# A change to a kernel

A Trainium2 kernel in Tile. Each change is traced through the code before it is run; then its result is given, and at the end why.

## The inputs

From the reference program:

~~~python
D_MODEL = 1024
BATCH = 1
SEQ = 512
DEPTH = 1
GRID_W = 64
CTX_LEN = 256
EPS = 1e-6
N_MOD = 6
SGU_WIDTH = 1024
SGU_CHUNK = 128
SGU_GROUPS = 8
SGU_GROUP_DIM = SGU_WIDTH // SGU_GROUPS
GLA_HEADS = 4
GLA_KEY_DIM = D_MODEL // 2
GLA_VAL_DIM = D_MODEL
GLA_HEAD_K = GLA_KEY_DIM // GLA_HEADS
GLA_HEAD_V = GLA_VAL_DIM // GLA_HEADS
GLA_RANK = 16
GLA_GATE_NORMALIZER = 16.0
GLA_CHUNK = 64
D_FF = 2816
CONV_K = 3
IN_SPLITS = (SGU_WIDTH, SGU_WIDTH, GLA_KEY_DIM, GLA_VAL_DIM, D_MODEL, D_MODEL, GLA_KEY_DIM, GLA_VAL_DIM, 2 * GLA_RANK)
D_IN = sum(IN_SPLITS)
OFF_KVG = sum(IN_SPLITS[:6])
kernel_name = "hybrid_sgu_gla_convglu_prefix_dit"
_drawn_inputs = setup_inputs
def setup_inputs(seed: int = 0) -> dict:
    key = jax.random.key(seed)
    ks = jax.random.split(key, 32)
    def nrm(k, shape, scale):
        return jax.random.normal(k, shape, jnp.float32) * scale
    def gain(k, shape):
        return 1.0 + nrm(k, shape, 0.1)
    D = D_MODEL
    return {
        "x": nrm(ks[0], (BATCH, SEQ, D), 1.0),
        "c": nrm(ks[1], (BATCH, D), 1.0),
        "ctx": nrm(ks[2], (BATCH, CTX_LEN, D), 1.0),
        "c_ctx": nrm(ks[3], (D,), 1.0),
        "w_ada": nrm(ks[4], (DEPTH, D, N_MOD * D), 0.5 * D ** -0.5),
        "b_ada": nrm(ks[5], (DEPTH, N_MOD * D), 0.01),
        "norm1_g": gain(ks[6], (DEPTH, D)),
        "norm2_g": gain(ks[7], (DEPTH, D)),
        "w_in": nrm(ks[8], (DEPTH, D, D_IN), D ** -0.5),
        "sgu_ln_g": gain(ks[9], (DEPTH, SGU_WIDTH)),
        "sgu_ln_b": nrm(ks[10], (DEPTH, SGU_WIDTH), 0.01),
        "sgu_w": nrm(ks[11], (DEPTH, SGU_GROUPS, SGU_CHUNK, SGU_CHUNK), 0.5 * SGU_CHUNK ** -0.5),
        "sgu_b": gain(ks[12], (DEPTH, SGU_GROUPS, SGU_CHUNK)),
        "gla_w2": nrm(ks[13], (DEPTH, 2, GLA_RANK, GLA_KEY_DIM), GLA_RANK ** -0.5),
        "gla_b2": nrm(ks[14], (DEPTH, 2, GLA_KEY_DIM), 0.1),
        "gla_norm_g": gain(ks[15], (DEPTH, GLA_VAL_DIM)),
        "w_br_a": nrm(ks[16], (DEPTH, SGU_WIDTH, D), SGU_WIDTH ** -0.5),
        "w_br_b": nrm(ks[17], (DEPTH, GLA_VAL_DIM, D), GLA_VAL_DIM ** -0.5),
        "w_o": nrm(ks[18], (DEPTH, D, D), D ** -0.5),
        "ffn_w_up": nrm(ks[19], (DEPTH, D, 2 * D_FF), D ** -0.5),
        "ffn_conv_w": nrm(ks[20], (DEPTH, CONV_K, CONV_K, D_FF), 1.0 / CONV_K),
        "ffn_conv_b": nrm(ks[21], (DEPTH, D_FF), 0.01),
        "ffn_w_down": nrm(ks[22], (DEPTH, D_FF, D), D_FF ** -0.5),
        "final_norm_g": gain(ks[23], (D,)),
    }
def setup_inputs(seed=0):
    import zlib
    import numpy as np
    out = dict(_drawn_inputs(seed))
    spreads = {}
    factors = {'ctx': 4.032,
     'c_ctx': 6.136,
     'b_ada': 5.034,
     'sgu_ln_g': 8.0,
     'sgu_ln_b': 64.0,
     'sgu_b': 4.652,
     'gla_w2': 2.708,
     'gla_b2': 8.0,
     'gla_norm_g': 5.028,
     'ffn_conv_b': 31.983}
    for name, (base, spread) in spreads.items():
        noise = np.random.default_rng([zlib.crc32(name.encode()), seed]).standard_normal(out[name].shape)
        drawn = base * np.exp(spread * noise) if base else spread * noise
        out[name] = __import__('jax').numpy.asarray(drawn.astype(out[name].dtype))
    for name, factor in factors.items():
        out[name] = (out[name] * factor).astype(out[name].dtype)
    return out
~~~

## The kernel

This version passes the check below. Parts that the changes do not touch are left out, as marked.

~~~python
from contextlib import ExitStack
import concourse.bass as bass
import concourse.tile as tile
from concourse import mybir
from concourse.masks import make_identity
from concourse._compat import with_exitstack
F32 = mybir.dt.float32
F32R = mybir.dt.float32r
BF16 = mybir.dt.bfloat16
U32 = mybir.dt.uint32
AF = mybir.ActivationFunctionType
ALU = mybir.AluOpType
AX = mybir.AxisListType
P = 128
D = 1024
S = 512
LC = 256
KT = 8
NH = 4
FF = 2816
FT = 22
GW = 64
EPS = 1e-6
O_U, O_VS, O_Q, O_R, O_GA, O_GB, O_K, O_V, O_LR = 0, 1024, 2048, 2560, 3584, 4608, 5632, 6144, 7168
HEAP = 43
LATE = 26
AHEAD = 4
HALF = (2, 2, 2, 2, 2, 1)
BLOCKS = len(HALF)
ENDS = 4
LEAD = 5
EARLY = 8
SUMS0 = 90
ADA2 = 7
DENSE = 10
SHSC = 6
WT = (1, 1)
RAW = 5
# ... lines 39 to 45 left out
):
    nc = tc.nc
    V, A, G, T = nc.vector, nc.scalar, nc.gpsimd, nc.tensor
    cp = stack.enter_context(tc.tile_pool(name="cp", bufs=1))
    wp = stack.enter_context(tc.tile_pool(name="wp", bufs=5))
    hp = stack.enter_context(tc.tile_pool(name="hp", bufs=HEAP))
    lp = stack.enter_context(tc.tile_pool(name="lp", bufs=LATE))
    sp = stack.enter_context(tc.tile_pool(name="sp", bufs=8))
    pm = stack.enter_context(tc.tile_pool(name="pm", bufs=4, space=bass.MemoryType.PSUM))
    pg = stack.enter_context(tc.tile_pool(name="pg", bufs=4, space=bass.MemoryType.PSUM))
    dp = stack.enter_context(tc.tile_pool(name="dp", bufs=1, space=bass.MemoryType.DRAM))
    cnt = [0]
    def nm(s):
        cnt[0] += 1
        return f"{s}_{cnt[0]}"
    def heap(shape, dt=F32, s="h"):
        return hp.tile(shape, dt, tag="h", name=nm(s))
    def late(shape, dt=F32, s="l"):
        return lp.tile(shape, dt, tag="l", name=nm(s))
    def small(n, s="s"):
        return sp.tile([P, n], F32, tag=f"sm{n}", name=nm(s))
    def mm():
        return pm.tile([P, 512], F32, tag="mm", name=nm("mm"))
    def gl():
        return pg.tile([P, 512], F32, tag="gl", name=nm("gl"))
    def const(shape, s, dt=F32):
        return cp.tile(shape, dt, tag=s, name=s)
    dma = nc.sync.dma_start
    def traced():
        return nc.cur_bb.bb.instructions
    def in_order(start, *engines):
        last = {}
        for i in traced()[start:]:
            e = i.engine
            if e in engines:
                if e in last:
                    tc.add_manual_dep(i, last[e], mybir.DependencyInfo(
                        mybir.DependencyClass.NoSync, mybir.DependencyReason.DATA), reason="in_order")
                last[e] = i.name
    ident = const([P, P], "ident")
# ... lines 86 to 105 left out
    def tok_load(ap, n, pool):
        tiles = []
        for t in range(n):
            pair = [pool([P, 512], s="xin") for _ in range(2)]
            for hf in range(2):
                dma(pair[hf], ap[t * P:(t + 1) * P, hf * 512:(hf + 1) * 512])
            tiles.append(pair)
        return tiles
    START = len(traced())
    xin = tok_load(x[0], 4, heap)
    specs = []
    def w_cols(w, c0, n=P, k0=0, kn=KT):
        specs.append((w[k0 * P:(k0 + kn) * P, c0:c0 + n].rearrange("(k p) c -> p k c", p=P), kn, n))
# ... lines 119 to 127 left out
    R_AT = len(specs)
# ... lines 129 to 135 left out
    def quarters(w, c0):
        return lambda b, row, col: w[(4 * b + 2 * row) * P:(4 * b + 2 * row + 2) * P,
                                     c0 + col * 512:c0 + (col + 1) * 512]
    def sum_tiles(blocks):
        return [[dp.tile([2 * P, 576], F32, name=nm("sum"))[:, :512] for _ in range(4)] for _ in range(blocks)]
    def w_block(ap, kn=2):
        specs.append((ap.rearrange("(k p) c -> p k c", p=P), kn, 512))
    def quarter(b, row, col):
        r0 = (4 * b + HALF[b] * row) * P
        return ffn_w_down[0][r0:r0 + HALF[b] * P, col * 512:(col + 1) * 512]
    sums = [[dp.tile([n * P, 576], F32, name=nm("sum"))[:, :512] for _ in range(4)] for n in HALF]
# ... lines 147 to 166 left out
    def sums_build(quarter, sums):
        for step in (((0, (0, 1)), (1, (1, 1)), (2, (1, 0)), (3, (0, 1))), ((0, (0, 0)), (3, (1, 1))),
                     ((1, 0),), ((2, 1),)):
            for b in range(len(sums)):
                for dst, src in step:
                    ap = quarter(b, *src) if isinstance(src, tuple) else sums[b][src]
                    after = next(z for z in reversed(traced()) if z.engine == T.engine)
                    start = len(traced())
                    if len(step) == 4:
                        G.dma_start(sums[b][dst], ap)
                    else:
                        G.dma_start(sums[b][dst], ap, accum_op=ALU.add)
                    for i in traced()[start:]:
                        if i.engine == G.engine:
                            tc.add_manual_dep(i, after.name, mybir.DependencyInfo(
                                mybir.DependencyClass.Sync, mybir.DependencyReason.SCHED_ONLY), reason="sums_build")
                    yield
    def gate_sums():
        for z in gate_weights:
            yield from sums_build(*z)
# ... lines 187 to 189 left out
    def stream_load(upto):
        while pos[0] < min(upto, len(specs)):
            i = pos[0]
            ap, kn, n = specs[i]
            raw = wp.tile([P, max(kn, 1024 // n), n], F32, tag="raw", name=nm("raw"), bufs=RAW)[:, :kn]
            dma(raw, ap)
            raws[i] = raw
            pos[0] += 1
    def stream_split(upto):
        while pos[1] < min(upto, len(specs)):
            i = pos[1]
            stream_load(i + 1)
            _, kn, n = specs[i]
            raw = raws.pop(i)
            wh = wp.tile([P, max(kn, 1024 // n), n], F32R, tag="wh", name=nm("wh"))[:, :kn]
            wl = wp.tile([P, max(kn, 1024 // n), n], F32R, tag="wl", name=nm("wl"))[:, :kn]
            A.copy(wh, raw)
            V.tensor_tensor(wl, raw, wh.bitcast(F32), op=ALU.subtract)
            splits[i] = (wh, wl)
            pos[1] += 1
    def split_parts():
        i = pos[1]
        stream_load(i + 1)
        _, kn, n = specs[i]
        raw = raws.pop(i)
        wh = wp.tile([P, max(kn, 1024 // n), n], F32R, tag="wh", name=nm("wh"))[:, :kn]
        wl = wp.tile([P, max(kn, 1024 // n), n], F32R, tag="wl", name=nm("wl"))[:, :kn]
        A.copy(wh, raw)
        splits[i] = (wh, wl)
        pos[1] += 1
        return lambda: V.tensor_tensor(wl, raw, wh.bitcast(F32), op=ALU.subtract)
    def weights():
        i = pos[2]
        pos[2] += 1
        for at, steps_ in building:
            for _ in range((i >= at and not (at == 1 and i >= R_AT and i % 5 in (1, 3))) + (at <= i < DENSE)):
                next(steps_, None)
        stream_split(i + 2)
        stream_load(i + 1 + AHEAD)
        return splits.pop(i)
    GROUPS = (1, 1, 1, 1, 2, 2)
    NG = len(GROUPS)
    G0 = [sum(GROUPS[:i]) for i in range(NG)]
    fv = [tuple(wp.tile([P, 2, 512], dt, tag=tag, name=nm(tag), **kw)
# ... lines 234 to 239 left out
    for raw in w2r:
        G.memset(raw, 0.0)
    def ada_load(g):
        wa = []
        cg = GROUPS[g] * P
        nk = 512 // cg
        for kp in range(KT // nk):
            for kind in range(2):
                t_ = (heap if g in (3, 4) else late)([P, nk, cg], s="wa")
                c0 = kind * D + G0[g] * P
                dma(t_, w_ada[0, kp * nk * P:(kp + 1) * nk * P, c0:c0 + cg].rearrange("(k p) c -> p k c", p=P))
                wa.append(t_)
        return wa
    first_rows = lambda i, c0, n: wi[2 * i * P:(2 * i + 2) * P, c0:c0 + n].rearrange("(k p) c -> p k c", p=P)
    def v_load(i):
        dma(fv[i][0], first_rows(i, O_V, 512))
    def qk_tile():
        fqk.append((heap([P, 2, 2, P], s="qkraw"), late([P, 2, 2, P], F32R, s="qkh"),
                    late([P, 2, 2, P], F32R, s="qkl")))
    def qk_load(i):
        qk_tile()
        for j, c0 in enumerate((O_Q, O_K)):
            dma(fqk[i][0][:, j], first_rows(i, c0, P))
    def one_load(k):
        for j, c0 in enumerate((O_Q, O_K)):
            dma(fqk[k // 2][0][:, j, k % 2], wi[k * P:(k + 1) * P, c0:c0 + P])
        dma(fv[k // 2][0][:, k % 2], wi[k * P:(k + 1) * P, O_V:O_V + 512])
    def rest_load(after):
        start = len(traced())
        for o, ap in ((0, norm2_g[0]), (8, sgu_ln_g[0]), (16, sgu_ln_b[0]), (24, gla_norm_g[0])):
            G.dma_start(rows_b[o:o + 8, :], r8(ap))
        G.dma_start(rows_b[32:40, :], gla_b2[0].rearrange("d (h p) -> (d h) p", p=P))
        for d in range(2):
            for m in range(3):
                G.dma_start(w2r[d][32 * m + 16 * d:32 * m + 16 * d + 16, :], gla_w2[0, d])
        for i in traced()[start:]:
            if i.engine == G.engine:
                tc.add_manual_dep(i, after.name, mybir.DependencyInfo(
                    mybir.DependencyClass.Sync, mybir.DependencyReason.SCHED_ONLY), reason="rest_load")
# ... lines 279 to 295 left out
    cin = tok_load(ctx[0], 2, late)
    in_order(START, nc.sync.engine)
    def behind_last(f, *engines):
        ends = [max(i for i, z in enumerate(traced()) if z.engine == e.engine) for e in engines]
        f()
        for e, i in zip(engines, ends):
            in_order(i, e.engine)
    bg = []
    def tick(n=1):
        for _ in range(n):
            while bg:
                try:
                    next(bg[0])
                    break
                except StopIteration:
                    bg.pop(0)
    def drain():
        while bg:
            tick()
    def split_act(src, n=512, s="a", lo_pool=heap, hi_pool=heap, eng=None):
        hi = hi_pool([P, n], F32R, s=s + "h")
        lo = lo_pool([P, n], F32R, s=s + "l")
        (eng or V.tensor_copy)(hi, src)
        V.tensor_tensor(lo, src, hi.bitcast(F32), op=ALU.subtract)
        return hi, lo
    def prod_k(ps, w, acts, k, c0, n):
        wh, wl = w
        ah, al = acts[k]
        for i, (a, b) in enumerate(((wh, ah), (wh, al), (wl, ah))):
            T.matmul(ps, a[:, k, :], b[:, c0:c0 + n], start=(k == 0 and i == 0), stop=(k == KT - 1 and i == 2))
    def prod_cm(ps, w, acts, c0=0, n=512):
        for k in range(KT):
            prod_k(ps, w, acts, k, c0, n)
    def prods_cm(pss, ws, acts, c0, n):
        for k in range(KT):
            ah, al = acts[k]
            for ps, (wh, wl) in zip(pss, ws):
                for i, (a, b) in enumerate(((wh, ah), (wh, al), (wl, ah))):
                    T.matmul(ps, a[:, k, :], b[:, c0:c0 + n], start=(k == 0 and i == 0),
                             stop=(k == KT - 1 and i == 2))
    def wide_step(ps, w, acts, t, k):
        wh, wl = w
        ah, al = acts[k]
        for i, (a, b) in enumerate(((ah, wh), (ah, wl), (al, wh))):
            T.matmul(ps, a[:, t * P:(t + 1) * P], b[:, k % 2, :], start=(k == 0 and i == 0),
                     stop=(k == KT - 1 and i == 2))
    def wide_tm(acts, done, step, at={}, strict=False):
# ... lines 343 to 351 left out
        for t in range(4):
            done(0, t, pss[t])
        start = len(traced())
        ws = [weights() for _ in range(KT // 2)]
        for t in range(4):
            if t == 2 and strict:
                in_order(start, T.engine)
            ps = (mm if t else gl)()
            for k in range(KT):
# ... lines 361 to 366 left out
    def rstd_of(ss, n, dim):
        r = small(n, "rstd")
        A.activation(r, ss, AF.Sqrt, bias=eps_t, scale=1.0 / dim)
        V.reciprocal(r, r)
        return r
    def columns(rows, n, name, bank=mm):
        ps = bank()
        T.transpose(ps[:, :n], rows, ident[:n, :n])
        cols_ = const([P, n], name)
        V.tensor_copy(cols_, ps[:, :n])
        return cols_
# ... lines 378 to 383 left out
    def silu_c():
        sg = small(16, "sg")
        A.activation(sg, cT, AF.Exp, scale=-1.0)
        V.tensor_scalar(sg, sg, 1.0, None, op0=ALU.add)
        V.reciprocal(sg, sg)
        V.tensor_tensor(cs[:, :, 0], cT[:, 0:8], sg[:, 0:8], op=ALU.mult)
        V.tensor_tensor(cs[:, :, 1], cT[:, 8:16], sg[:, 8:16], op=ALU.mult)
# ... lines 391 to 402 left out
    def norm_sq(pair, hf, ss):
        junk = heap([P, 512], BF16, s="junk")
        A.activation(junk, pair[hf], AF.Square, accum_out=ss[:, hf:hf + 1])
    def rstd_a(ss):
        s1, v, r = small(1, "ss1"), small(1, "v"), small(1, "r")
        V.tensor_tensor(s1, ss[:, 0:1], ss[:, 1:2], op=ALU.add)
        V.tensor_scalar(v, s1, 1.0 / D, EPS, op0=ALU.mult, op1=ALU.add)
        A.activation(r, v, AF.Ln)
        A.activation(r, r, AF.Exp, scale=-0.5)
        return v, r
    def rstd_b(v, r):
        t_ = small(1, "t")
        V.tensor_tensor(t_, r, r, op=ALU.mult)
        V.scalar_tensor_tensor(t_, t_, -0.5, v, op0=ALU.mult, op1=ALU.mult)
        V.scalar_tensor_tensor(r, t_, 1.5, r, op0=ALU.add, op1=ALU.mult)
    def norm_scale(pair, r, split=False):
        V.tensor_scalar(pair[0], pair[0], r, None, op0=ALU.mult)
        if split:
            A.mul(pair[1], pair[1], r)
        else:
            V.tensor_scalar(pair[1], pair[1], r, None, op0=ALU.mult)
    def norm_tiles(tiles, then):
        n = len(tiles)
        ss = [small(2, "ss") for _ in range(n)]
        todo = [(t, hf) for t in range(n) for hf in range(2)]
# ... lines 428 to 440 left out
    STRICT = len(traced())
    xps = [(mm, gl)[k > 3]() for k in range(6)]
    def x_turn(ps, t, k):
        T.transpose(ps[:, t * P:(t + 1) * P], xin[t][k // 4][:, (k % 4) * P:(k % 4 + 1) * P], ident)
    fx = [None] + [heap([P, S], s="xT") for _ in range(KT - 1)]
    def x_out(k, ps, eng):
        eng(fx[k], ps)
# ... lines 448 to 465 left out
    def x_late(k):
        ps = gl()
        for t in range(4):
            x_turn(ps, t, k)
        x_out(k, ps, A.copy)
# ... lines 471 to 473 left out
    def first_hi(*tiles):
        for raw, wh, _ in tiles:
            A.copy(wh, raw)
    def first_lo(*tiles):
        for raw, wh, wl in tiles:
            V.tensor_tensor(wl, raw, wh.bitcast(F32), op=ALU.subtract)
    def one_hi(z, kk):
        raw, wh, _ = ((q[:, :, kk] if z in fqk else q[:, kk]) for q in z)
        A.copy(wh, raw)
    def one_lo(z, kk):
        raw, wh, wl = ((q[:, :, kk] if z in fqk else q[:, kk]) for q in z)
        V.tensor_tensor(wl, raw, wh.bitcast(F32), op=ALU.subtract)
    def first_split(i):
        for z in (fqk[i], fv[i]):
            first_hi(z)
            first_lo(z)
    hx, hc, fc = [], [], []
    def ada_dot(g):
        cg = GROUPS[g] * P
        wa = was.pop(g)
        nk = 512 // cg
        aps = gl()
        for k in range(KT):
            for kind in range(2):
                j = kind + 2 * (k % 2)
                T.matmul(aps[32 * j:32 * j + 32, :cg], cs[:, k, :], wa[2 * (k // nk) + kind][:, k % nk, :],
                         start=(k < 2), stop=(k >= KT - 2), tile_position=(0, 32 * j))
        return [heap([P, cg], s="asb"), aps[:, :cg]]
# ... lines 502 to 536 left out
    def ctx_turn(k2):
        ps = gl()
        for kk in range(2):
            k = 2 * k2 + kk
            for t in range(2):
                o = kk * 256 + t * P
                T.transpose(ps[:, o:o + P], cin[t][k // 4][:, (k % 4) * P:(k % 4 + 1) * P], ident)
        return ps
    def ctx_mod(k2, ps):
        f = heap([P, 2, LC], s="hcf")
        hi = heap([P, 2, LC], F32R, s="hch")
        lo = heap([P, 2, LC], F32R, s="hcl")
        for kk in range(2):
            k = 2 * k2 + kk
            A.activation(f[:, kk, :], ps[:, kk * 256:(kk + 1) * 256], AF.Identity, bias=bm_[:, k, 1:2],
                         scale=am[:, k, 1:2])
            fc.append(f[:, kk, :])
            hc.append((hi[:, kk, :], lo[:, kk, :]))
        V.tensor_copy(hi, f)
        V.tensor_tensor(lo, f, hi.bitcast(F32), op=ALU.subtract)
    def lr_stack(dst, ps):
        V.tensor_copy(dst, ps)
        V.tensor_tensor(dst[64:96, :], ps[64:96, :], dst[64:96, :].bitcast(F32), op=ALU.subtract)
    def lr_part(ps, f, k0):
        for k in range(k0, k0 + 4):
            j = 32 * (k % 4)
            T.matmul(ps[j:j + 32, :], w_lr[:, k, :], f[k], start=(k < 4), stop=(k >= 4), tile_position=(0, j))
    def lr_out(dst, sb, sel, n):
        ps = gl()
        for z, part in enumerate(sb):
            T.matmul(ps[:96, :n], sel.rearrange("p a b -> p (a b)"), part, start=(z == 0), stop=(z == len(sb) - 1))
        lr_stack(dst, ps[:96, :n])
    QS = float(P) ** -0.5
    kxs, qxs = {}, {}
    def first_step(i, k, z):
        ah, al = hx[k]
        _, wh, wl = (fqk if i < 2 else fv)[k // 2]
        w, a = ((wh, ah), (wh, al), (wl, ah))[z]
        if i < 2:
            a, b = w[:, i, k % 2, :], a
        else:
            a, b = a[:, (i - 2) * P:(i - 1) * P], w[:, k % 2, :]
        T.matmul(fps[i], a, b, start=(k == 0 and z == 0), stop=(k == KT - 1 and z == 2))
    def first_out(i):
        if i < 2:
            t_ = heap([P, S], s="kq")
            (qxs, kxs)[i][0] = t_
            if i == 0:
                A.mul(t_, fps[0], QS)
            else:
                V.tensor_copy(t_, fps[1])
        else:
            v_out(i - 2, fps[i])
    def v_out(t, ps):
        pairs = [heads[h]["v"][t] for h in range(2)]
        for h, (hi, _) in enumerate(pairs):
            A.copy(hi, ps[:, h * 256:(h + 1) * 256])
        for h, (hi, lo) in enumerate(pairs):
            V.tensor_tensor(lo, ps[:, h * 256:(h + 1) * 256], hi.bitcast(F32), op=ALU.subtract)
    def split_ps(hi, lo, ps):
        A.copy(hi, ps)
        V.tensor_tensor(lo, ps, hi.bitcast(F32), op=ALU.subtract)
    heads = [dict() for _ in range(NH)]
    o_tok = []
    def v_tiles(h):
        v = [[late([P, 2, 256], F32R, s=s_) for _ in range(2)] for s_ in ("vx", "vx", "vc")]
        heads[h]["v"] = [[z[:, t % 2, :] for z in v[t // 2]] for t in range(6)]
    w2s = []
    def w2_stack():
        for raw in w2r:
            st = late([96, 512], F32R, s="w2s")
            V.tensor_copy(st, raw)
            V.tensor_tensor(st[32:64, :], raw[32:64, :], st[32:64, :].bitcast(F32), op=ALU.subtract)
            w2s.append(st)
# ... lines 611 to 621 left out
    AT = {1: 1, 2: 0, 3: 1, 4: 0}
# ... lines 623 to 640 left out
    for k in range(1, KT):
# ... lines 642 to 664 left out
        if k == 1:
            rest_load(traced()[-1])
        if k == 4:
            vec_b = columns(rows_b, 40, "vec_b", gl)
# ... lines 669 to 683 left out
    V.tensor_copy(kxs[1], kps)
    in_order(STRICT, T.engine, A.engine, V.engine)
    fx_kept = []
    for k in range(KT):
        d = dp.tile([P, S], F32, name=nm("fx"))
# ... lines 689 to 701 left out
    def gate_col(h):
        return ([b2[:, d * 4 + h:d * 4 + h + 1] for d in range(2)],
                [w2s[d][:, h * P:(h + 1) * P] for d in range(2)])
    def step_zc(h):
        S_ = heads[h]
# ... lines 707 to 718 left out
        A.activation(l, l, AF.Exp, scale=-1.0)
        A.activation(l, l, AF.Ln, bias=one_t)
# ... lines 721 to 733 left out
    def step_zx(h):
        S_ = heads[h]
# ... lines 736 to 777 left out
    def step_decay(h):
        S_ = heads[h]
        kx, qx, kc = kxs.pop(h), qxs.pop(h), kcs.pop(h)
        v4 = lambda ap: ap.rearrange("p (i t) -> p i t", i=4)
        S_["q"], S_["k"] = [], []
        for d in range(2):
            V.tensor_tensor(S_["ek"][d], v4(kx), S_["ek"][d], op=ALU.mult)
            S_["k"].append(S_["ek"][d])
        V.tensor_tensor(S_["ec"], S_["ec"], kc.unsqueeze(1).to_broadcast([P, 2, LC]), op=ALU.mult)
        for d in range(2):
            V.tensor_tensor(S_["eq"][d], v4(qx), S_["eq"][d], op=ALU.mult)
            S_["q"].append(S_["eq"][d])
    def mm3(ps, a, b, start, stop):
        for z, (p_, q_) in enumerate(((a[0], b[0]), (a[0], b[1]), (a[1], b[0]))):
            T.matmul(ps, p_, q_, start=(start and z == 0), stop=(stop and z == 2))
    def step_z(h):
        gates = step_zx(h), step_zc(h)
        for g in gates:
            next(g)
        for g in gates:
            list(g)
        step_decay(h)
    def step_transpose(h):
        S_ = heads[h]
# ... lines 802 to 817 left out
    def step_scores(h):
        S_ = heads[h]
        for d in range(2):
            sc = gl()
            for i in range(4):
                T.matmul(sc[:, i * P:(i + 1) * P], S_["k"][d][:, i, :], S_["q"][d][:, i, :], start=True, stop=True)
            V.copy_predicated(pmask[d], masks[d].unsqueeze(1).to_broadcast([P, 4, P]),
                              sc.rearrange("p (i t) -> p i t", i=4))
        pt = heap([P, 512], s="pt")
        V.tensor_tensor(pt.rearrange("p (i t) -> p i t", i=4), pmask[0], pmask[1], op=ALU.add)
        S_["pt"] = split_act(pt, s="pt", lo_pool=late, hi_pool=late, eng=A.copy)
        S_["qs"] = [split_act(z.rearrange("p i t -> p (i t)"), s="q", lo_pool=late, hi_pool=late, eng=A.copy) for z in S_["q"]]
    def split_st(pair, raw):
        A.copy(pair[0], raw)
        V.tensor_tensor(pair[1], raw, pair[0].bitcast(F32), op=ALU.subtract)
    def step_s0(h):
        S_ = heads[h]
# ... lines 835 to 847 left out
    def step_u(h, n0, n1):
        S_ = heads[h]
        for n in range(n0, n1):
            for d in range(2):
                i, j = (n, n + 1) if d == 0 else (3 - n, 2 - n)
                u = gl()
                mm3(u[:, :256], [z[:, i, :] for z in S_["kT"][d]], S_["v"][i], True, True)
                raw = heap([P, 256], s="stt")
                V.tensor_tensor(raw, u[:, :256], S_["raw", d], op=ALU.add)
                V.tensor_scalar(raw, raw, S_["dec"][d][:, i:i + 1], None, op0=ALU.mult)
                S_["raw", d] = raw
                split_st(S_["st"][d][j], raw)
    def step_o(h, part):
        S_ = heads[h]
# ... lines 862 to 875 left out
    def hook():
        hooked[0] += 1
        if hooked[0] % 2 and pos[2] < R_AT:
            next(building[1][1], None)
        if hooks:
            f = hooks.pop(0)
            f[0](*f[1:])
    kcs = {}
    def ctx_k(h, part):
        ps = mm()
        for k in range(KT):
            wh, wl = part(k)
            ah, al = hc[k]
            for i, (a, b) in enumerate(((wh, ah), (wh, al), (wl, ah))):
                T.matmul(ps[:, :LC], a, b, start=(k == 0 and i == 0), stop=(k == KT - 1 and i == 2))
        kcs[h] = heap([P, LC], s="kc")
        A.copy(kcs[h], ps[:, :LC])
        hook()
    def o_tiles(h):
        heads[h]["o"] = [(late if h < 2 else heap)([P, 2, 256], s="o") for _ in range(2)]
        o_tok.append(heads[h]["o"])
    def x_unit(store, h):
        w = weights()
        ps = mm()
        prod_cm(ps, w, hx)
        store[h] = heap([P, S], s="kq")
        if store is qxs:
            A.mul(store[h], ps, QS)
        else:
            V.tensor_copy(store[h], ps)
        hook()
        return lambda k: [z[:, k, :] for z in w]
    def v_units():
        ws = [weights() for _ in range(KT // 2)]
        v = []
        for t in range(6):
            ps = mm()
            for k in range(KT):
                wide_step(ps, ws[k // 2], hx if t < 4 else hc, t % 4, k)
            v.append(split_act(ps, s="v", lo_pool=late if t < 3 else heap, hi_pool=late, eng=A.copy))
            for h in (2, 3):
                heads[h].setdefault("v", []).append([z[:, (h - 2) * 256:(h - 1) * 256] for z in v[t]])
            hook()
            hook()
    def steps(h):
        if h + 1 < NH:
            rest = [(step_u, h, 0, 3), (step_z, h + 1), (lambda: None,)]
        else:
            rest = [(step_u, h, n, n + 1) for n in range(3)]
        return [(step_transpose, h), (step_scores, h), (step_s0, h)] + rest + [(step_o, h, 0), (step_o, h, 1)]
# ... lines 926 to 945 left out
    def k1_part(k):
        if k == 4:
            list(step_zc(0))
        return [z[:, k, :] for z in k1]
# ... lines 950 to 968 left out
    def sgu_load(i):
        sw.append(late([P, 4, P], s="sw"))
        dma(sw[i], sgu_w[0, 4 * i:4 * i + 4].rearrange("g p q -> p g q"))
        sgb.append(heap([P, 4, P], s="sgb"))
        dma(sgb[i], sgu_b[0:1, 4 * i:4 * i + 4, :].rearrange("o g p -> o (g p)").to_broadcast([P, 512]))
    def sgu_turn(i):
        ps = gl()
        for g in range(4):
            T.transpose(ps[:, g * P:(g + 1) * P], sw[i][:, g, :], ident)
        swT.append(heap([P, 4, P], s="swT"))
        V.tensor_copy(swT[i], ps)
        sgu_hl.append(split_act(swT[i].rearrange("p g q -> p (g q)"), s="sw", lo_pool=late, hi_pool=late, eng=A.copy))
    sgu_hl = []
    def sgu_bias(i):
        ps = gl()
        for z, w_ in enumerate(sgu_hl[i]):
            T.matmul(ps, ones_r, w_, start=(z == 0), stop=(z == 1))
        for g in range(4):
            V.scalar_tensor_tensor(sgb[i][:, g, :], ps[:, g * P:(g + 1) * P],
                                   lnb[:, 4 * i + g:4 * i + g + 1], sgb[i][:, g, :], op0=ALU.mult, op1=ALU.add)
    bc_g = {}
    cols = {}
    def ada2(*kinds, ahead=ADA2):
        todo = [(kind, j) for kind in kinds for j in range(2)]
        at = lambda kind, j: 2048 + ("g1", "sh", "sc", "g2").index(kind) * 1024 + j * 512
        acc = []
        for kind, j in todo:
            a_ = late([P, 512], s="acc")
            A.mul(a_.rearrange("p (b r) -> p b r", b=4), ident.unsqueeze(1).to_broadcast([P, 4, P]), 0.0)
            c0 = at(kind, j)
            dma(a_[0:1, :], b_ada[0:1, c0:c0 + 512])
            acc.append(a_)
        coming, steps_ = [], [(k, i) for k in range(KT) for i in range(len(todo))]
        for n in range(len(steps_) + ahead):
            if n < len(steps_):
                k, i = steps_[n]
                c0 = at(*todo[i])
                w_ = late([P, 512], s="wa2")
                dma(w_, w_ada[0, k * P:(k + 1) * P, c0:c0 + 512])
                coming.append(w_)
            if n >= ahead:
                k, i = steps_[n - ahead]
                behind_last(lambda: V.scalar_tensor_tensor(acc[i], coming.pop(0), cs[:, k, 0:1], acc[i],
                                                           op0=ALU.mult, op1=ALU.add), V)
            yield
        pairs = []
        for a_ in acc:
            pairs.append(split_act(a_, s="acc", eng=A.copy))
            yield
        yield
        yield
        for (ah, al), (kind, j) in zip(pairs, todo):
            ps = gl()
            T.matmul(ps, ones_r, ah, start=True, stop=False)
            T.matmul(ps, ones_r, al, start=False, stop=True)
            if kind in ("g1", "g2"):
                t_ = late([P, 512], s=kind)
                A.copy(t_, ps)
                bc_g[kind, j] = t_
            else:
                t_ = heap([P, 4, P], s="dg")
                V.tensor_tensor(t_, ps.rearrange("p (b r) -> p b r", b=4),
                                ident.unsqueeze(1).to_broadcast([P, 4, P]), op=ALU.mult)
                if kind not in cols:
                    cols[kind] = const([P, 8], "col_" + kind)
                V.reduce_sum(cols[kind][:, j * 4:j * 4 + 4], t_, axis=AX.X)
            yield
    a_kept, ob_kept = {}, {}
    def spill(src, start=G.dma_start):
        d = dp.tile([P, S], F32, name=nm("kept"))
        start(d, src)
        return d
    ugs, spills = [], []
    def sgu_part(j):
        ug = ugs[j]
        ps = gl()
        for t in range(4):
            T.matmul(ps[:, t * P:(t + 1) * P], vraw[j // 4][t][:, (j % 4) * P:(j % 4 + 1) * P], swT[j // 4][:, j % 4, :], start=True, stop=True)
        s_ = heap([P, 4, P], s="sg")
        V.scalar_tensor_tensor(s_, ps.rearrange("p (t r) -> p t r", t=4), lng[:, j:j + 1],
                               sgb[j // 4][:, j % 4, :].unsqueeze(1).to_broadcast([P, 4, P]), op0=ALU.mult, op1=ALU.add)
        V.tensor_tensor(ug, s_.rearrange("p t r -> p (t r)"), ug, op=ALU.mult)
        spills.append((j, ug))
    hx_sums = {}
    def hx_sum(b):
        def quad(i, hf):
            t_ = heap([P, 2, 256], s="fq")
            for kk in range(2):
                dma(t_[:, kk], fx_kept[4 * b + 2 * i + kk][:, hf * 256:(hf + 1) * 256])
            return t_
        def kept(name, t_, p, q, op):
            V.tensor_tensor(t_, p, q, op=op)
            pair = [pool([P, 2, 256], F32R, s="xs") for pool in (heap, late)]
            A.copy(pair[0], t_)
            V.tensor_tensor(pair[1], t_, pair[0].bitcast(F32), op=ALU.subtract)
            hx_sums[name, b] = pair
        a21, a22, a11 = quad(0, 1), quad(1, 1), quad(0, 0)
        yield
        kept("p1", a22, a21, a22, ALU.subtract)
        yield
        kept("s2", a22, a22, a11, ALU.subtract)
        a12 = quad(1, 0)
        yield
        kept("s3", a21, a11, a21, ALU.subtract)
        yield
        V.tensor_tensor(a12, a12, a22, op=ALU.add)
        for kk in range(2):
            hi, lo = (z[:, 256:512] for z in hx[4 * b + kk])
            A.copy(hi, a12[:, kk])
            V.tensor_tensor(lo, a12[:, kk], hi.bitcast(F32), op=ALU.subtract)
        yield
    sums_of = [hx_sum(0), hx_sum(1)]
    def piece():
        for z in sums_of:
            next(z)
    ups = []
    def u_out():
        ug = heap([P, S], s="ug")
        A.activation(ug, ups.pop(0), AF.Gelu)
        ugs.append(ug)
    for j in range(KT):
        w = weights()
        ups.append(mm())
        for k in range(KT):
            prod_k(ups[-1], w, hx, k, 0, S)
            if k == 3:
                hook()
                for _ in range((0, 0, 0, 1, 1, 2, 2, 1)[j]):
                    u_out()
        hook()
        if j == 3:
            piece()
        if j > 5:
            piece()
    u_out()
    while hooks:
        hook()
    ob_t = {}
    def of_sums(found):
        return lambda name: ([lambda kk, t, z=z: z[:, kk, t * P:(t + 1) * P] for z in found(name, b)] for b in range(2))
    def r_quad(name):
        i, hf = int(name[1]) - 1, int(name[2]) - 1
        for b in range(2):
            yield [lambda kk, t, b=b, z=z: hx[4 * b + 2 * i + kk][z][:, (2 * hf + t) * P:(2 * hf + t + 1) * P]
                   for z in range(2)]
    x_sum = of_sums(lambda name, b: hx_sums[name, b])
    def r_sum(name):
        return r_quad("a12") if name == "q4" else x_sum(name)
    def r_silu(src):
        z = late([P, 512], s="obt")
        A.activation(z, src, AF.Silu)
        return z
    def r_gate(hf, t, z):
        for hh in range(2):
            h = 2 * hf + hh
            zh = z[:, hh * 256:(hh + 1) * 256]
            V.scalar_tensor_tensor(zh, o_tok[h][t // 2][:, t % 2, :], ors[:, h, t:t + 1], zh,
                                   op0=ALU.mult, op1=ALU.mult)
        ob_t[hf, t] = z
    def ob_turn(j):
        hf, jj = j // 4, j % 4
        ps = gl()
        for t in range(4):
            T.transpose(ps[:, t * P:(t + 1) * P], ob_t[hf, t][:, jj * P:(jj + 1) * P], ident)
        f = heap([P, S], s="obf")
        A.mul(f, ps, gng[:, j:j + 1])
        ob_kept[j] = spill(f, adma)
    def taken(ps, pool=late):
        t_ = pool([P, 512], s="dt")
        A.copy(t_, ps)
        return t_
    def combine(a, b, op, pool=late):
        t_ = pool([P, 512], s="dc")
        V.tensor_tensor(t_, a, b, op=op)
        return t_
    def gate_product(banks, ops, first=False):
        zs = []
        for a in ops:
            zs.append((weights(), a))
            tick(ticks.pop(0))
        for t in range(2):
            for b, ((wh, wl), (hi, lo)) in enumerate(zs):
                for kk in range(2):
                    for i, (a, w) in enumerate(((hi, wh), (hi, wl), (lo, wh))):
                        T.matmul(banks[t], a(kk, t), w[:, kk, :], start=(first and b == 0 and kk == 0 and i == 0),
                                 stop=(b == 1 and kk == 1 and i == 2), skip_group_check=True)
    banks = []
    def gate(out, pool, at={}, mids=late, quad=r_quad, sum_=r_sum, pool1=None):
        pool1 = pool1 or pool
        fresh = not banks
        banks.extend([bank() for _ in range(2)] for bank in (mm, gl, mm) if fresh)
        X, Z, Y = banks
        banks.reverse()
        later = lambda i: at.get(i, lambda: None)()
        gate_product(X, quad("a11"), True)
        if fresh:
            m1 = [taken(z, mids) for z in X]
        else:
            for t in range(2):
                A.copy(Y[t], X[t])
        later(0)
        gate_product(Z, sum_("p1"), True)
        m5 = [taken(z, mids) for z in Z]
        later(1)
        gate_product(X, sum_("s2"))
        u2 = [taken(z, mids) for z in X]
        later(2)
        gate_product(Y, quad("a21"), fresh)
        for t in range(2):
            out(0, t, combine(Y[t], m1[t], ALU.add, pool) if fresh else Y[t])
        later(3)
        gate_product(X, sum_("s3"))
        for t in range(2):
            out(1, t + 2, combine(m5[t], X[t], ALU.subtract, pool1))
        later(4)
        gate_product(Z, sum_("q4"))
        for t in range(2):
            out(1, t, combine(Z[t], u2[t], ALU.subtract, pool1))
        later(5)
        gate_product(X, quad("a22"))
        later(6)
        for t in range(2):
            out(0, t + 2, X[t])
    orv = const([P, 4, 4], "orv")
    V.tensor_scalar(orv, oss, 1.0 / 256, None, op0=ALU.mult)
    A.activation(orv, orv, AF.Sqrt, bias=eps_t, scale=1.0)
    V.reciprocal(orv, orv)
    ors = orv
    pending = []
    def r_out(hf, t, src):
        z = r_silu(src)
        if (hf, t) in ((0, 0), (0, 1), (1, 2), (1, 3)):
            r_gate(hf, t, z)
        else:
            pending.append((hf, t, z))
    def r_step(i):
        if i < 2:
            piece()
        if i in (3, 5):
            sgu_load(i // 2 - 1)
    bg += [ada2("g1", ahead=5), ada2("sh", "sc", ahead=SHSC)]
    ticks = [0] * 4 + [1] * 6 + [0] * 4 + [0, 0] + [1, 0] * 6 + [0, 0] + [1] * 12 + [0, 1] * 7 + [1, 1, 2] * 5
    gate(r_out, heap, {i: lambda i=i: r_step(i) for i in range(7)}, heap)
    vraw = [[None] * 4 for _ in range(2)]
    stats = const([P, 4, 2, 6], "stats")
    def vs_out(hf, t, src):
        z = vraw[hf][t] = heap([P, 512], s="vr") if not hf else src
        A.activation(z, src, AF.Gelu)
        V.bn_stats(stats[:, t, hf, :], z)
    def vs_step(i):
        if i < 4:
            r_gate(*pending.pop(2 if i < 2 else 0))
        if i in (1, 2):
            sgu_turn(i - 1)
        if i in (3, 5):
            sgu_bias(i // 2 - 1)
        if i > 0:
            ob_turn(i - 1)
    SGU_ORDER = (4, 5, 6, 7, 0, 1, 2, 3)
    gate(vs_out, heap, {i: lambda i=i: vs_step(i) for i in range(7)}, late, pool1=late)
    mv = const([P, 4, 2], "mv")
    for t in range(4):
        V.bn_aggr(mv[:, t, :], stats[:, t, :, :])
    var = const([P, 4], "var")
    A.activation(var, mv[:, :, 1], AF.Sqrt, bias=eps_t, scale=1.0)
    V.reciprocal(var, var)
    for hf in (1, 0):
        for t in range(4):
            z = vraw[hf][t]
            V.tensor_scalar(z, z, mv[:, t, 0:1], var[:, t:t + 1], op0=ALU.subtract, op1=ALU.mult)
    def sgu_step(i):
        while spills:
            j, ug = spills.pop(0)
            a_kept[j] = spill(ug, adma)
        for n in ((), (0, 1), (2, 3), (4, 5), (6, 7), (), ())[i]:
            sgu_part(SGU_ORDER[n])
    def squash(dst, name):
        def out(hf, t, src):
            z = src if hf else heap([P, 512], s=name)
            A.activation(z, src, AF.Sigmoid)
            dst[hf, t] = z
        return out
    def restore(d, acts, s_):
        t_ = heap([P, S], s=s_)
        dma(t_, d)
        return lambda: acts.append(split_act(t_, s=s_, eng=A.copy))
    def restores(kept_, s_):
        acts, behind_ = [], []
        def step():
            n = len(acts) + len(behind_)
            if n < KT:
                behind_.append(restore(kept_[n], acts, s_))
            if len(behind_) > (2 if n < KT else 0):
                behind_.pop(0)()
        return acts, step
    sga, sgb_t = {}, {}
    def ga_step(i):
        if i < 2:
            ob_turn(i + 6)
        sgu_step(i)
    gate(squash(sga, "sga"), heap, {i: lambda i=i: ga_step(i) for i in range(7)}, late)
    found = {}
    def a_prep():
        tiles = {}
        for i, hf in ((0, 0), (0, 1), (1, 1), (1, 0)):
            for b in range(2):
                t_ = heap([P, 2, 256], s="aq")
                for kk in range(2):
                    dma(t_[:, kk], a_kept[4 * b + 2 * i + kk][:, hf * 256:(hf + 1) * 256])
                tiles[f"a{i + 1}{hf + 1}", b] = t_
            yield
        def kept(name, b, src):
            hi, lo = heap([P, 2, 256], F32R, s="ah"), late([P, 2, 256], F32R, s="al")
            A.copy(hi, src)
            V.tensor_tensor(lo, src, hi.bitcast(F32), op=ALU.subtract)
            found[name, b] = hi, lo
        for name in ("a11", "p1", "s2", "a21", "s3", "q4", "a22"):
            for b in range(2):
                a11, a12, a21, a22 = (tiles["a" + z, b] for z in ("11", "12", "21", "22"))
                if name == "p1":
                    p1 = tiles["p1", b] = heap([P, 2, 256], s="aq")
                    V.tensor_tensor(p1, a12, a22, op=ALU.subtract)
                    kept(name, b, p1)
                elif name == "s2":
                    p1 = tiles["p1", b]
                    V.tensor_tensor(p1, p1, a11, op=ALU.subtract)
                    kept(name, b, p1)
                elif name == "s3":
                    V.tensor_tensor(a12, a11, a12, op=ALU.subtract)
                    kept(name, b, a12)
                elif name == "q4":
                    V.tensor_tensor(a21, a21, tiles["p1", b], op=ALU.add)
                    kept(name, b, a21)
                else:
                    kept(name, b, tiles[name, b])
                yield
    a_steps = a_prep()
    def a_step(n):
        behind_last(lambda: [next(a_steps, None) for _ in range(n)], V)
    ob, ob_step = restores(ob_kept, "ob")
    def gb_step(i):
        a_step((4, 2, 2, 2, 2, 2, 2)[i])
    gate(squash(sgb_t, "sgb"), heap, {i: lambda i=i: gb_step(i) for i in range(7)})
    def bra_out(hf, t, src):
        V.tensor_tensor(sga[hf, t], src, sga[hf, t], op=ALU.mult)
    def bra_step(i):
        a_step((2, 0, 0, 0, 0, 0, 0)[i])
        if i > 2:
            ob_step()
    a_sum = of_sums(lambda name, b: found.pop((name, b)))
    gate(bra_out, heap, {i: lambda i=i: bra_step(i) for i in range(7)}, late, a_sum, a_sum)
    mg = []
    def mg_turn(j):
        ps = gl()
        for t in range(4):
            T.transpose(ps[:, t * P:(t + 1) * P], sgb_t[j // 4, t][:, (j % 4) * P:(j % 4 + 1) * P], ident)
        mg.append(split_act(ps, s="mg", lo_pool=late, eng=A.copy))
    def brb_done(hf, t, ps):
        z = sgb_t[hf, t]
        V.tensor_tensor(z, ps, z, op=ALU.mult)
        V.tensor_tensor(z, z, sga[hf, t], op=ALU.add)
    def brb_step():
        ob_step()
        tick((1 + (len(ob) >= 8)))
    wide_tm(ob, brb_done, brb_step, {(2 + j // 2, 4 * (j % 2)): lambda j=j: mg_turn(j) for j in range(4)})
    am2 = const([P, 8], "am2")
    def ada2_end():
        drain()
        V.tensor_scalar(am2, cols["sc"], 1.0, None, op0=ALU.add)
        V.tensor_tensor(am2, am2, n2g, op=ALU.mult)
    x1 = []
    for t in range(4):
        row = []
        for hf in range(2):
            t_ = late([P, 512], s="x1")
            dma(t_, x[0, t * P:(t + 1) * P, hf * 512:(hf + 1) * 512])
            row.append(t_)
        x1.append(row)
    crow = [late([110, P], s="crow") for _ in range(2)]
    cw = ffn_conv_w[0].rearrange("a b (f p) -> (a b f) p", p=P)
    dma(crow[0], cw[0:110])
    dma(crow[1][0:88, :], cw[110:198])
    dma(crow[1][88:110, :], r8(ffn_conv_b[0]))
    ccol = const([P, 220], "ccol")
    def crow_turn(i):
        ps = gl()
        T.transpose(ps[:, :110], crow[i], ident[:110, :110])
        V.tensor_copy(ccol[:, i * 110:(i + 1) * 110], ps[:, :110])
    ss2 = const([P, 4, 2], "ss2")
    h2 = [(heap([P, S], F32R, s="h2h"), heap([P, S], F32R, s="h2l")) for _ in range(KT)]
    xs_t = []
    def norm2_root(t):
        s_ = small(1, "n2s")
        V.reduce_sum(s_, ss2[:, t, :], axis=AX.X)
        return rstd_of(s_, 1, D)
    def norm2_scale(t, r):
        xs = [heap([P, 512], s="xs") for _ in range(2)]
        V.tensor_scalar(xs[0], x1[t][0], r, None, op0=ALU.mult)
        A.mul(xs[1], x1[t][1], r)
        xs_t.append(xs)
    def norm2_turn(hf):
        pss = []
        for k2 in range(4):
            ps = gl()
            for kk in range(2):
                k = 2 * k2 + kk
                for tt in range(2):
                    o = kk * 256 + tt * P
                    T.transpose(ps[:, o:o + P], xs_t[2 * hf + tt][k // 4][:, (k % 4) * P:(k % 4 + 1) * P], ident)
            pss.append(ps)
        return pss
    def norm2_out(hf, k2, ps, hi=V.tensor_copy):
        f = heap([P, 512], s="h2f")
        for kk in range(2):
            k = 2 * k2 + kk
            A.activation(f[:, kk * 256:(kk + 1) * 256], ps[:, kk * 256:(kk + 1) * 256], AF.Identity,
                         bias=cols["sh"][:, k:k + 1], scale=am2[:, k:k + 1])
        for kk in range(2):
            fk = f[:, kk * 256:(kk + 1) * 256]
            hh, hl = (z[:, hf * 256:(hf + 1) * 256] for z in h2[2 * k2 + kk])
            (hi if kk else V.tensor_copy)(hh, fk)
            V.tensor_tensor(hl, fk, hh.bitcast(F32), op=ALU.subtract)
    def wo_add(hf, t, ps):
        tmp = late([P, 512], s="yt")
        V.tensor_tensor(tmp, ps, bc_g["g1", hf], op=ALU.mult)
        V.tensor_tensor(x1[t][hf], x1[t][hf], tmp, op=ALU.add)
        return lambda: A.activation(tmp, x1[t][hf], AF.Square, accum_out=ss2[:, t, hf:hf + 1])
    N2 = []
    def turn_first():
        N2.append(len(traced()))
        N2.append(norm2_turn(0))
        for k2 in range(2):
            norm2_out(0, k2, N2[1][k2], A.copy)
    def wo_done(hf, t, ps):
        square = wo_add(hf, t, ps)
        if hf == 0 or t < 2:
            square()
            if hf:
                norm2_scale(t, norm2_root(t))
        elif t == 2:
            for k2 in (2, 3):
                norm2_out(0, k2, N2[1][k2], A.copy)
            square()
            r = norm2_root(t)
            N2.extend((split_parts(), r))
        else:
            norm2_scale(2, N2[3])
            square()
            norm2_scale(t, norm2_root(t))
            N2[2]()
    hooks += [(lambda j=j: (mg_turn(j), tick(WT[0])),) for j in range(4, 8)] + [(tick, WT[1])] * 4 + [(ada2_end,)]
    hooks += [(crow_turn, 0), (crow_turn, 1)]
    wide_tm(mg, wo_done, hook, {(2, 6): turn_first})
    gpair = []
    def conv_part(f, pa, pv):
        wcol = lambda tap: ccol[:, tap * FT + f:tap * FT + f + 1]
        a_ = heap([P, 8, GW], s="ca")
        A.copy(a_, pa)
        acc = heap([P, 8, GW], s="cacc")
        A.activation(acc, pa, AF.Identity, bias=ccol[:, 198 + f:199 + f], scale=wcol(4))
        for tap in (0, 1, 2, 3, 5, 6, 7, 8):
            dy, dx = tap // 3 - 1, tap % 3 - 1
            r0, r1 = max(0, -dy), 8 - max(0, dy)
            c0, c1 = max(0, -dx), GW - max(0, dx)
            o = acc[:, r0:r1, c0:c1]
            V.scalar_tensor_tensor(o, a_[:, r0 + dy:r1 + dy, c0 + dx:c1 + dx], wcol(tap), o, op0=ALU.mult, op1=ALU.add)
        A.activation(acc, acc, AF.Gelu)
        n = HALF[f // 4]
        if f % n == 0:
# ... lines 1438 to 1455 left out
    stream_split(pos[2] + 2)
    in_order(N2[0], T.engine, A.engine, V.engine)
    conv_part(0, pss[0], pss[1])
    def act_both(src, pool=heap):
        hi = pool(list(src.shape), F32R, s="dah")
        lo = pool(list(src.shape), F32R, s="dal")
        A.copy(hi, src)
        V.tensor_tensor(lo, src, hi.bitcast(F32), op=ALU.subtract)
        return hi, lo
    def tile_op(a, b, op):
        t_ = heap(list(a.shape), s="ds")
        V.tensor_tensor(t_, a, b, op=op)
        return t_
    kept = {}
    def quads(b):
        (a11, a21), (a12, a22) = gpair[2 * b:2 * b + 2]
        return a11, a12, a21, a22
    def all_preps():
        pool = lambda: late if len(ready) < EARLY else heap
        for b in range(BLOCKS):
            yield act_both(gpair[2 * b][0], pool())
# ... lines 1477 to 1490 left out
        def last(b):
            V.tensor_tensor(kept[b], quads(b)[1], kept[b], op=ALU.add)
            return act_both(kept[b])
# ... lines 1494 to 1500 left out
    def prep(n):
        while len(ready) < n:
            z = next(preps, None)
            if z is None:
                break
            ready.append(z)
    EARLY_AT = {3: 1, 7: 2, 11: 3, 15: 4, 18: 5, 20: 7, 21: EARLY}
    for f in range(1, FT):
# ... lines 1509 to 1513 left out
        if f == 4:
            bg.append(ada2("g2", ahead=12))
        last = max(i for i, z in enumerate(traced()) if z.engine == V.engine)
        tick(4 if f < 7 else 2)
        in_order(last, V.engine)
        prep(EARLY_AT.get(f, 0))
    fng = []
# ... lines 1521 to 1526 left out
    def out_add(pv, hf, t, c0, n, op=ALU.add):
        tmp = late([P, n], s="yt")
        xv = x1[t][hf][:, c0:c0 + n]
        V.tensor_tensor(tmp, pv, bc_g["g2", hf][:, c0:c0 + n], op=ALU.mult)
        V.tensor_tensor(xv, xv, tmp, op=op)
        return tmp, xv
    def out_step(pv, hf, t, c0, n, part):
        tmp, xv = out_add(pv, hf, t, c0, n)
        A.activation(tmp, xv, AF.Square, accum_out=ss3[:, t, part:part + 1])
    def out_tok(t, part, before):
        b_, r = small(1, "n3b"), small(1, "n3r")
        start = len(traced())
        part()
        if before > 1:
# ... lines 1541 to 1545 left out
        V.reciprocal(r, r)
        in_order(start, V.engine)
        def finish():
            A.mul(xg[t], xg[t], r)
            adma(out[0, t * P:(t + 1) * P, 0:512], xg[t])
            V.scalar_tensor_tensor(x1[t][1], x1[t][1], r, fng[1], op0=ALU.mult, op1=ALU.mult)
            dma(out[0, t * P:(t + 1) * P, 512:1024], x1[t][1])
        return finish
    n, todo = [0], []
    def product_in(ps, t, z, first, last):
        (wh, wl), (ah, al) = z
        n_ = ah.shape[1]
        for kk in range(n_):
            hi, lo = (y[:, kk, t * P:(t + 1) * P] for y in (ah, al))
            for i, (a, w) in enumerate(((hi, wh), (hi, wl), (lo, wh))):
                T.matmul(ps, a, w[:, kk, :], start=(first and kk == 0 and i == 0),
                         stop=(last and kk == n_ - 1 and i == 2), skip_group_check=True)
    def operands():
        behind_last(lambda: prep(n[0] + LEAD), A, V)
        z = weights(), ready[n[0]]
        ready[n[0]] = None
        n[0] += 1
        return z
    def products(banks, first=True, stop=False, blocks=BLOCKS):
        for b in range(blocks):
            z = operands()
            for t in range(2):
                product_in(banks[t], t, z, first and b == 0, stop and b == blocks - 1)
            if todo:
                todo.pop(0)()
    def combine(a, b, op):
        t_ = late([P, 512], s="dc")
        V.tensor_tensor(t_, a, b, op=op)
        return t_
    def taken(ps):
        t_ = late([P, 512], s="dt")
        A.copy(t_, ps)
        return t_
    def left(t, src):
        out_step(src, 0, t, 0, 512, 0)
        xg.append(late([P, 512], s="xg"))
        V.tensor_tensor(xg[t], x1[t][0], fng[0], op=ALU.mult)
    X, Z = [gl() for _ in range(2)], [gl() for _ in range(2)]
    Y = [mm() for _ in range(2)]
# ... lines 1590 to 1619 left out
        def part():
            out_step(Z[t], 1, t, 0, 512, 1)
            while ends:
                ends.pop()()
        ends.append(out_tok(t, part, 1))
    ends.pop()()
_INS = ['x', 'c', 'ctx', 'c_ctx', 'w_ada', 'b_ada', 'norm1_g', 'norm2_g', 'w_in', 'sgu_ln_g', 'sgu_ln_b', 'sgu_w',
        'sgu_b', 'gla_w2', 'gla_b2', 'gla_norm_g', 'w_br_a', 'w_br_b', 'w_o', 'ffn_w_up', 'ffn_conv_w', 'ffn_conv_b',
        'ffn_w_down', 'final_norm_g']
_OUTS = [((1, 512, 1024), 'float32')]
def kernel(**inputs):
# ... lines 1631 to 1637 left out
    for name in _INS:
        a = _np.ascontiguousarray(inputs[name])
        arrays[f"in_{name}_dram"] = a
        args.append(nc.dram_tensor(f"in_{name}_dram", a.shape, _mybir.dt.from_np(a.dtype), kind="ExternalInput").ap())
    for i, (shape, dtype) in enumerate(_OUTS):
        dt = _mybir.dt.from_np(_np.dtype(dtype))
        args.append(nc.dram_tensor(f"out_{i}_dram", shape, dt, kind="ExternalOutput").ap())
    with _tile.TileContext(nc) as tc:
        backbone_kernel(tc, *args)
    r = _run(nc, [arrays], core_ids=[0])
    got = tuple(r.results[0][f"out_{i}_dram"] for i in range(len(_OUTS)))
    return got[0]
~~~

## The check

Each version is built for the chip and then run in the instruction-level simulator with its race detector on. The run must end, and the outputs must be finite and agree with the reference within bounds. A version can fail by a data race, a semaphore race, a deadlock, NaN or inf, wrong values, a read of memory that it has not written, or a refusal by the build. The simulator fills memory that was never written with NaN and refuses most reads of bytes that still belong to an earlier tile. Tile gives a tile its slot at its first write; tiles of one tag take their slots in the order in which the code first writes them, while other ready work may be reordered; a deadlock over slots is found when the kernel is built.

## Change 1, to the kernel above

~~~diff
--- before.py
+++ after.py
@@ -1098,11 +1098,12 @@
         hook()
         if j == 3:
             piece()
-        if j > 5:
+        if j == 7:
             piece()
     u_out()
     while hooks:
         hook()
+    piece()
     ob_t = {}
     def of_sums(found):
         return lambda name: ([lambda kk, t, z=z: z[:, kk, t * P:(t + 1) * P] for z in found(name, b)] for b in range(2))
@@ -1189,6 +1190,7 @@
         later(6)
         for t in range(2):
             out(0, t + 2, X[t])
+    PIN = len(traced())
     orv = const([P, 4, 4], "orv")
     V.tensor_scalar(orv, oss, 1.0 / 256, None, op0=ALU.mult)
     A.activation(orv, orv, AF.Sqrt, bias=eps_t, scale=1.0)
@@ -1317,6 +1319,7 @@
             ob_step()
     a_sum = of_sums(lambda name, b: found.pop((name, b)))
     gate(bra_out, heap, {i: lambda i=i: bra_step(i) for i in range(7)}, late, a_sum, a_sum)
+    in_order(PIN, V.engine)
     mg = []
     def mg_turn(j):
         ps = gl()
~~~

### Trace

1. The diff, in order.
 - Hunk 1a: in the `for j in range(KT)` loop, `if j > 5: piece()` becomes `if j == 7: piece()`; one fewer `piece()` there. It touches the generators `hx_sum(0)` and `hx_sum(1)`, heap tiles `fq` and `xs`, late tiles `xs` (tags "h" and "l").
 - Hunk 1b: one `piece()` is added after `while hooks: hook()`.
 - Hunk 2: `PIN = len(traced())` before `orv`; no instruction.
 - Hunk 3: `in_order(PIN, V.engine)` after the `bra_out` gate; NoSync edges between consecutive vector instructions traced since PIN.

2. Count of `piece()` calls. Before: j=3, j=6, j=7, then `r_step(0)`, `r_step(1)`: five. After: j=3, j=7, after hooks, then two: five. `hx_sum` has yields: after the quads, after p1, after s2 with the a12 load, after s3, after the a12 addition: five yields. Five `next` calls raise no StopIteration.

3. What each call now does. Call 1 at j=3 loads a21, a22, a11. Call 2 (formerly j=6, now j=7) makes p1. Call 3 (formerly j=7, now after the hooks) makes s2 and loads a12. Call 4 in `r_step(0)` makes s3; call 5 in `r_step(1)` updates `hx`. The consumers: `sum_("p1")` comes after `later(0)`, `sum_("s2")` after `later(1)`. Both `hx_sums["p1", b]` and `hx_sums["s2", b]` exist before `gate`. Names are in time.

4. Does call 5 still overwrite `hx[...][256:512]` only after its readers? It still follows every u product and the a11, p1 products of gate r. `a11` reads columns 0 to 255. a12's old half is read by u and by earlier q/k/v units, all traced earlier. Unmoved.

5. First-write order in the slot tags. Moving p1 past the j=6 tail and s2 past `u_out()` changes the order of "h" first writes. Formerly `xs` of p1 preceded the j=7 `ug` writes; now some `ug` tiles come first. Does a later-allocated tile need a release that depends on something behind it? The `fq` tiles are held longer, until p1, s2 and s3. a22 is released after the a12 addition in call 5, as before; a11 and a21 after s3, as before. Growth is therefore not in those but in delay: `xs` tiles are allocated later, which lowers heap and late occupancy in between. At call 3, a12 (one heap tile per b) and `xs` join whatever the hooks have left, and after `u_out()` the eighth `ug` is present. At the start of `gate`, the live set equals the former one. A peak before that is no higher, since tiles only arrive later.

6. Hunk 3: which vector instructions lie between PIN and the end? The r gate itself is before PIN? PIN sits right after the definition of `gate` and before `orv`; so the range covers the r, vs, ga, gb and bra gates, vector work in full trace order. Background `ada2` vector steps are inside too, from `tick` in `gate_product`.

7. Does the pin agree with edges already there? `behind_last` in `ada2` and `a_step` gives edges along trace order, the same direction, so no cycle among edges alone. Every edge goes from a later-traced instruction to an earlier one. Data dependences also follow trace order.

8. Slots can break this. A tile waits for a release depending on accessors traced earlier or later. If a first write at trace position p needs a slot whose holder's last reader is traced after p, the unpinned scheduler could not resolve that either when slots go in first-write order, unless the needed reader can run ahead. The pin stops vector instructions from running ahead of a blocked vector first write. So is there a tile whose release is traced after a vector write needing its slot?

9. Tight candidates on tag "h", 43 slots, in the vs/ga stretch: `vraw[0]` 4, `ug` 8, `sgb` 2, `swT` 2, `o` for h=2,3 4, `obf`, `sg`. In the r gate: the `heap` pool is used for `mids` (default late) and `pool1`; the second argument `heap` is `pool`, then `mids=heap`? The signature is `gate(out, pool, at, mids, ...)`: r gives heap for both. Live: 32 or fewer `hx` parts of unknown pool, `xs` pairs 6 heap, `ug` 8. The full total cannot be formed because the `hx` allocation is left out.

10. Is a holder released only by later-traced work? Tiles traced later that free a slot, such as `ug` via `sgu_part` then `spill`, are traced in ga, after the vs writes. If live-at-trace counts exceeded 43 at any trace point, the passing code, whose tiles of one tag are first written in code order, would need a later-traced read to free a slot; that read may go ahead only if its own inputs are already written. `sgu_part` allocates `sg` itself in the same tag, so it cannot pass a blocked first write. Similar for `combine` and `kept`.

11. Non-allocating vector reads that free tiles do exist: `r_gate` on `pending` frees `o` tiles, and `bra_out` works in place.

12. `r_gate(*pending.pop(...))` is in `vs_step`, after tiles `obt` (late) are written; it reads `ors` and `o_tok`. It frees heap `o` tiles, and could formerly run ahead of vs `combine` writes. Yet each vs `later(i)` precedes the write that follows it.

13. Weight splits: `wl` vector subtractions are in the pin. `stream_split(i+2)` traces splits two ahead; with `wh` at 5 slots a split traced needs weights i-3 consumed by earlier matmuls. Order agrees.

14. Forecast: a pass. The riskiest new access is the pinned vector first writes competing for heap slots; the line that bears on it is that one-tag first writes already follow code order, and every added edge points backward in the trace.

Verdict before the run: it passes the check (chance of passing: 69 in 100).

### Result

The version deadlocked.

~~~text
DeadlockException: Deadlock detected!
Tile raw_824_3571 (needed by I-3572, InstDMACopy from kernel.py::195) is waiting for a slot of tag 'raw' of pool 'wp' (bufs=5); all of that tag's slots are held by raw_783_3384, raw_795_3440, raw_799_3450, raw_811_3506, raw_815_3516.
Tile gl_831_3614 (needed by I-3615, InstMatmult from kernel.py::1133) is waiting for a slot of tag 'gl' of pool 'pg' (bufs=4); all of that tag's slots are held by gl_689_2968, gl_690_2969, gl_818_3550, gl_819_3557.
Tile swl_805_3490 (needed by I-3492, InstTensorTensor from kernel.py::319) is waiting for a slot of tag 'l' of pool 'lp' (bufs=26); all of that tag's slots are held by acc_716_3081, acc_717_3084, dt_784_3410, dt_785_3412, dt_800_3476, dt_801_3478, obt_734_3169, obt_736_3175, obt_748_3227, obt_750_3233, obt_758_3276, obt_760_3280, obt_769_3323, obt_770_3325, swh_804_3489, wa2_732_3141, wa2_742_3189, wa2_746_3198, wa2_780_3376, wa2_796_3442, xs_677_2936, xs_679_2941, xs_682_2948, xs_685_2956, xs_702_3015, xs_704_3020.
If the tiles on a line above must be live at the same time, raise bufs= for their tag or give some of them another tag.
  line 1648, in kernel: with _tile.TileContext(nc) as tc:
~~~

## Trying a fix

`swl_805`, first written by the vector subtract I-3492 in `sgu_turn(1)`, finds all 26 slots of tag "l" held: 8 `obt`, 6 `xs`, 5 `wa2`, 4 `dt`, 2 `acc`, `swh_804`. In trace order the first `sw` pair would be live too, 29 with `swl_805`, so some release must run ahead. The matmuls of `sgu_bias(0)` did. The next ones are vector work: the `ada2` step that reads `wa2_732`, traced at the a21 product. Hunk 3's `in_order(PIN, V.engine)` puts it behind I-3492. The same pin stops the `wl` subtracts and the read of `gl_818`, so "raw" and "gl" stall too. The pin must end before this stretch. Closing it after the r gate keeps an order that the run had already got through; more "l" slots would cost SBUF.

~~~diff
--- before.py
+++ after.py
@@ -1212,4 +1212,5 @@
     ticks = [0] * 4 + [1] * 6 + [0] * 4 + [0, 0] + [1, 0] * 6 + [0, 0] + [1] * 12 + [0, 1] * 7 + [1, 1, 2] * 5
     gate(r_out, heap, {i: lambda i=i: r_step(i) for i in range(7)}, heap)
+    in_order(PIN, V.engine)
     vraw = [[None] * 4 for _ in range(2)]
     stats = const([P, 4, 2, 6], "stats")
@@ -1320,5 +1321,4 @@
     a_sum = of_sums(lambda name, b: found.pop((name, b)))
     gate(bra_out, heap, {i: lambda i=i: bra_step(i) for i in range(7)}, late, a_sum, a_sum)
-    in_order(PIN, V.engine)
     mg = []
     def mg_turn(j):
~~~

With the pin closed after the r gate, the `wl` subtract and the `ada2` step behind it can pass I-3492, and `wa2_732` gives its slot to `swl_805`. The r gate keeps its pinned vector order and the three moved `piece()` calls stay. No tile is added. The remaining risk is that the later `piece()` calls or the pinned r gate leave a different schedule that blocks another slot in vs or after; the return to the former freedom there makes that unlikely. Chance of passing: 83 in 100.

The patched version passed the check.

The run confirms that the shorter pin removes the deadlock and that the moved `piece()` calls pass with it; the patched version was not run on a chip. The patch cures the fault but gives up the pinned vector order in the vs, ga, gb and bra gates. The forecast's "the three moved `piece()` calls" is wrong: two moved, the second and the third.

## Why change 1 failed

`in_order` adds an edge from each vector instruction to the one traced before it. Tiles of one tag are first written in code order, so a blocked first write needs a release from an instruction free to run ahead. Before the change, `behind_last` tied the `ada2` read only to the preceding `wl` subtract, and neither needed a new "l" slot. Both could pass the blocked write; under the pin, which puts them behind it, neither can.

On a chip. The build stops while the instructions are being ordered, so no program exists and nothing reaches a chip.

The trace in hindsight. Step 8 asked the right question, whether a slot's release is traced after a vector write that needs it. Step 9 then examined only tag "h" and stopped at "The full total cannot be formed". Tag "l" was never counted, although `gate(vs_out, heap, ..., late, pool1=late)` draws its `mids` from it and `LATE = 26` is printed.

Step 11 listed vector reads that free tiles and missed the `scalar_tensor_tensor` of `ada2`, which step 6 had already placed inside the pinned range. Step 12 called the `o` tiles that `r_gate` frees heap tiles, but `o_tiles` takes those of heads 0 and 1 from `late`. The printed `ticks` list gives six steps in the r gate and two by the s2 product of vs. With `ahead=5` that leaves five `wa2` live and the next release in a21, after `later(2)`.

Step 13 closed with "Order agrees" after checking only the `wh` slots, and its index is off by one: `stream_split(i + 2)` stops at split i+1, which needs the slot of weights i-4. Step 14 rested on backward-pointing edges, which do not exclude a cycle through a slot. Step 5 says that the `fq` tiles are held longer, but their last reads, in calls 4 and 5, did not move.

To carry over. When a change pins one engine to trace order, count the live tiles of every tag whose first writes that engine makes or waits for in the range. Where the count exceeds `bufs`, check whether every instruction that could free a slot is traced later on that same engine, or waits for one that is, through data or through a slot.
